# A change to a kernel

A Trainium2 kernel in raw Bass for eight cores. Each change is traced through the code before it is run; then its result is given, and at the end why.

## The inputs

From the reference program:

~~~python
D_MODEL = 1024
BATCH = 8
SEQ = 2048
DEPTH = 2
N_META = 16
BLOCK = 128
META_PAD = BLOCK - N_META
HEAD_DIM = 64
ROPE_THETA = 10000.0
NORM_EPS = 1e-6
NEG_INF = -1e30
SWA_HEADS = D_MODEL // (2 * HEAD_DIM)
SWA_KV_HEADS = SWA_HEADS // 4
SWA_GROUP = SWA_HEADS // SWA_KV_HEADS
SWA_WINDOW = 128
SWA_WIDTH = SWA_HEADS * HEAD_DIM
SWA_KV_WIDTH = SWA_KV_HEADS * HEAD_DIM
CONV_CHANNELS = D_MODEL // 2
CONV_WIDTH = 31
CONV_LN_EPS = 1e-5
SB_HEADS = D_MODEL // HEAD_DIM
SB_WIDTH = SB_HEADS * HEAD_DIM
AB_SPLITS = (SWA_WIDTH, SWA_KV_WIDTH, SWA_KV_WIDTH, SWA_WIDTH, 2 * CONV_CHANNELS, CONV_CHANNELS)
AB_IN = sum(AB_SPLITS)
AB_MIX = SWA_WIDTH + CONV_CHANNELS
SB_SPLITS = (SB_WIDTH, SB_WIDTH, SB_WIDTH, SB_WIDTH)
SB_IN = sum(SB_SPLITS)
N_EVEN = (DEPTH + 1) // 2
N_ODD = DEPTH // 2
def setup_inputs(seed: int = 0) -> dict:
    key = jax.random.key(seed)
    ks = jax.random.split(key, 16)
    f32 = jnp.float32
    nrm = lambda k, s: jax.random.normal(k, s, dtype=f32)
    return {
        "x": nrm(ks[0], (BATCH, SEQ, D_MODEL)),
        "meta_tokens": nrm(ks[1], (N_META, D_MODEL)),
        "ab_pre_norm": 1.0 + 0.05 * nrm(ks[2], (N_EVEN, D_MODEL)),
        "ab_w_in": nrm(ks[3], (N_EVEN, D_MODEL, AB_IN)) * D_MODEL ** -0.5,
        "ab_sinks": nrm(ks[4], (N_EVEN, SWA_HEADS)),
        "ab_conv_w": nrm(ks[5], (N_EVEN, CONV_WIDTH, CONV_CHANNELS)) * CONV_WIDTH ** -0.5,
        "ab_conv_b": 0.02 * nrm(ks[6], (N_EVEN, CONV_CHANNELS)),
        "ab_conv_ln_g": 1.0 + 0.05 * nrm(ks[7], (N_EVEN, CONV_CHANNELS)),
        "ab_conv_ln_b": 0.02 * nrm(ks[8], (N_EVEN, CONV_CHANNELS)),
        "ab_w_pw2": nrm(ks[9], (N_EVEN, CONV_CHANNELS, CONV_CHANNELS)) * CONV_CHANNELS ** -0.5,
        "ab_w_out": nrm(ks[10], (N_EVEN, AB_MIX, D_MODEL)) * AB_MIX ** -0.5,
        "ab_post_norm": 1.0 + 0.05 * nrm(ks[11], (N_EVEN, D_MODEL)),
        "sb_pre_norm": 1.0 + 0.05 * nrm(ks[12], (N_ODD, D_MODEL)),
        "sb_w_in": nrm(ks[13], (N_ODD, D_MODEL, SB_IN)) * D_MODEL ** -0.5,
        "sb_w_out": nrm(ks[14], (N_ODD, SB_WIDTH, D_MODEL)) * SB_WIDTH ** -0.5,
        "sb_post_norm": 1.0 + 0.05 * nrm(ks[15], (N_ODD, D_MODEL)),
    }
~~~

## The kernel

This version passes the check below. Parts that the changes do not touch are left out, as marked.

~~~python
import numpy as np
from contextlib import ExitStack
import concourse.bass as bass
import concourse.mybir as mybir
from concourse.bass_utils import run_bass_kernel_spmd
F32 = mybir.dt.float32
BF16 = mybir.dt.bfloat16
AF = mybir.ActivationFunctionType
ALU = mybir.AluOpType
D = 1024
T = 2176
NB = 17
PAD = 112
SEQ = 2048
NEG = -240000.0
NEG_SB = -30000.0
NOC = 22
W0C = NOC * 128
EPS = 1e-6
C_K, C_V, C_Q, C_GLU, C_GA, C_GB = 0, 1, 2, 6, 14, 18
W0_PARTS = [(0, 2), (2, 6), (6, 10), (10, 14), (14, 18), (18, 22)]
K_ID, K_TRI, K_COMP, K_ONES, K_ONE, K_ID32 = 0, 128, 256, 384, 512, 576
K_SBM = 608
NCB = K_SBM + 512
D_L0M = NCB
NCD = NCB + 256
V_GPRE0, V_GPRE1, V_CW, V_CB, V_LNG, V_LNB = 0, 8, 16, 16 + 128, 16 + 132, 16 + 136
V_META1, V_META0, V_SINK = 156, 157, 158
NVEC = 162
R_GPOST0, R_GPOST1 = 0, 1024
NROW = 2048
class Engine:
    def __init__(self, e):
        self.e = e
        self.seen = {}
    def wait_ge(self, sem, value):
        if value > self.seen.get(sem.name, 0):
            self.seen[sem.name] = value
            self.e.wait_ge(sem, value)
class Arena:
    def __init__(self, ap, nwords):
        self.ap = ap
        self.n = nwords
        self.off = 0
    def f32(self, n):
        assert self.off + n <= self.n, ('SBUF arena overflow', self.off, n, self.n)
        a = self.ap[:, self.off:self.off + n]
        self.off += n
        return a
    def bf16(self, n):
        w = (n + 1) // 2
        return self.f32(w).bitcast(BF16)
    def mark(self):
        return self.off
    def reset(self, m):
        self.off = m
CH = [(0, 4), (4, 4), (8, 4), (12, 3), (15, 2)]
NCH = len(CH)
NT = [1, 2] + [3] * 15
SC = [sum(NT[:n]) for n in range(NB + 1)]
CHUNK_OF = [c for c, (_, nb) in enumerate(CH) for _ in range(nb)]
LAST_MAIN = NCH - 2
def lo_of(c):
    return PAD if c == 0 else 0
def slot_conv(c):
    return 3 * CH[c][1]
def slot_ln(c):
    return 3 * CH[c][1] + 4
def slot_pw(c):
    return 3 * CH[c][1] + 8
def slot_out(c):
    return 3 * CH[c][1] + 12
STEPS = [(j, m) for j in range(8) for m in range(j + 1, -1, -1)]
NS = len(STEPS)
CARRY = [sum(1 for _, m in STEPS[:i] if m > 0) for i in range(NS + 1)]
GROUPS = ([('g', n) for n in range(3)] + [('q', n) for n in range(3)] + [('k', n) for n in range(3)] + [('v', m) for m in range(7)]
          + [('v', 7), ('g', 3), ('q', 3), ('k', 3), ('k', 4), ('v', 8)])
NG = len(GROUPS)
NEARLY = 16
UNITS = [(k, hf) for k, (kind, n) in enumerate(GROUPS) for hf in ((0, 1) if kind in 'gq' or (kind == 'k' and n < 4) else (2,))]
UNIT0 = 2
GATES_EV = 18
def col0(i):
    j, m = STEPS[i]
    return 128 if m == j + 1 else 0
def carried(g):
    return CARRY[NS] * (g // NS) + CARRY[g % NS]
def blocks_of(k):
    kind, n = GROUPS[k]
    return {'g': 4 * n + 5, 'q': 4 * n + 5, 'k': min(4 * n + 4, NB), 'v': min(2 * n + 2, NB)}[kind]
def nslots(it):
    if it < 0:
        return 30
    return slot_out(it) + 2 * CH[it][1] if it < NCH else 11
# ... lines 95 to 122 left out
MAIN = {it: main_items(it) for it in range(-1, NCH + 1)}
def ahead(it, s, d):
    return [i for kind, i in (MAIN[it][s + d] if s + d < len(MAIN[it]) else []) if kind == 'T']
def in_slot(it, s, kind, i):
    return 0 <= s < len(MAIN[it]) and (kind, i) in MAIN[it][s]
def out_blocks(it, s):
    found = []
    for c, t in ((it - 1, s + nslots(it - 1)), (it, s)):
        if 0 <= c < NCH:
            for k in range(CH[c][1]):
                off = t - slot_out(c) - 2 * k
                if 0 <= off <= 9:
                    found.append((c, k, off))
    return found
OUT_BANKS = [(6, 7), (2, 3), (4, 5), (6, 7)]
ITS = [(it, s) for it in range(-1, NCH + 1) for s in range(nslots(it))]
MAIN_BANK = {}
for _it, _s in ITS:
    for _k, _off in [(k, off) for c, k, off in out_blocks(_it, _s) if off == 6]:
        MAIN_BANK[_it, _s, 'T1', _k] = len(MAIN_BANK) % 2
    for _kind, _i in MAIN[_it][_s]:
        MAIN_BANK[_it, _s, _kind, _i] = len(MAIN_BANK) % 2
def build():
    nc = bass.Bass('TRN2', target_bir_lowering=False, dynamic_dma_scratch_size=4096)
    dt = lambda name, shape, kind='ExternalInput': nc.dram_tensor(name, shape, F32, kind=kind).ap()
# ... lines 148 to 160 left out
    x1d = nc.dram_tensor('x1d', [3, 128, 8, 512], BF16, kind='Internal').ap()
    w0_r = w0_d.rearrange('(k p) n -> p k n', p=128)
    rope3 = rope_d.rearrange('p (k n) -> p k n', k=2)
    with ExitStack() as st:
        NW = 56220
        arena_t = st.enter_context(nc.sbuf_tensor('arena', [128, NW], F32))
        ps = st.enter_context(nc.psum_tensor('ps', [128, 4096], F32))
        A = Arena(arena_t, NW)
        def sem(name):
            return st.enter_context(nc.semaphore(name))
        def bank(i):
            return ps[:, i * 512:(i + 1) * 512]
        def bankbf(i):
            return ps[:, i * 512:(i + 1) * 512].bitcast(BF16)
        cst = A.bf16(NCB)
        vecs = A.f32(NVEC)
        rows = A.f32(D)
# ... lines 178 to 180 left out
        ors = A.f32(33)
# ... lines 182 to 234 left out
        mixT1 = A.bf16(8 * SEQ).rearrange('p (k n) -> p k n', k=8)
        qT1s.append(A.bf16(SEQ))
        kT1s.append(A.bf16(9 * 256).rearrange('p (m r k) -> p m r k', m=9, r=2))
        v1s.append(A.bf16(9 * 256).rearrange('p (m r d) -> p m r d', m=9, r=2))
        gT1 = A.bf16(SEQ)
        e_sb = [A.f32(1024).rearrange('p (s r q) -> p s r q', s=2, r=2) for _ in range(4)]
        sx = [A.f32(512).rearrange('p (s q) -> p s q', s=2) for _ in range(2)]
        sp = [A.bf16(512).rearrange('p (s q) -> p s q', s=2) for _ in range(2)]
        a_sb = [A.bf16(1024).rearrange('p (s r q) -> p s r q', s=2, r=2) for _ in range(3)]
        wout1 = A.bf16(8 * D).rearrange('p (k n) -> p k n', k=8)
        hr1 = [A.f32(D) for _ in range(4)]
        ptmp1 = [A.f32(512) for _ in range(2)]
        junk1 = A.bf16(D)
        d_cst, d_mask, d_vecs, d_rows, d_cs = sem('d_cst'), sem('d_mask'), sem('d_vecs'), sem('d_rows'), sem('d_cs')
        d_w0 = [sem('d_w0_%d' % i) for i in range(len(W0_PARTS))]
        d_wpw2, d_wout0, d_wout1, d_out = sem('d_wpw2'), sem('d_wout0'), sem('d_wout1'), sem('d_out')
        d_w1 = [sem('d_w1_%d' % i) for i in range(2)]
        d_xin = [sem('d_xin%d' % i) for i in range(2)]
        d_hl = [sem('d_hl%d' % i) for i in range(3)]
        d_hs = [sem('d_hs%d' % i) for i in range(3)]
        d_us = sem('d_us')
        d_x1s = [sem('d_x1s%d' % i) for i in range(2)]
        d_x1l = [sem('d_x1l%d' % i) for i in range(3)]
        d_hr = [sem('d_hr%d' % i) for i in range(4)]
# ... lines 259 to 266 left out
                                                           sem('s_ln'), sem('s_r'), sem('s_mixa'))
        s_cv, s_y, s_st, s_mean, s_msq, s_var, s_lnv, s_rstd, s_zc, s_z = (
            sem('s_cv'), sem('s_y'), sem('s_st'), sem('s_mean'), sem('s_msq'), sem('s_var'), sem('s_lnv'), sem('s_rstd'),
            sem('s_zc'), sem('s_z'))
        s_cact, s_pw, s_mixc = sem('s_cact'), sem('s_pw'), sem('s_mixc')
        s_op, s_osq, s_oss, s_ome, s_ors, s_oe, s_hadd = (sem('s_op'), sem('s_osq'), sem('s_oss'), sem('s_ome'), sem('s_ors'),
                                                          sem('s_oe'), sem('s_hadd'))
        s_sq1, s_me1, s_rs1, s_xs1, s_xT1, s_xn1 = (sem('s_sq1'), sem('s_me1'), sem('s_rs1'), sem('s_xs1'), sem('s_xT1'),
                                                    sem('s_xn1'))
        s_pj, s_ev, s_gate = sem('s_pj'), sem('s_ev'), sem('s_gate')
        s_pad = sem('s_pad')
        s_z1, s_e, s_t, s_s, s_sp, s_P, s_cy, s_X, s_a, s_o, s_mix = (
            sem('s_z1'), sem('s_e'), sem('s_t'), sem('s_s'), sem('s_sp'), sem('s_P'), sem('s_cy'), sem('s_X'), sem('s_a'),
            sem('s_o'), sem('s_mix'))
        def dims(c):
            b0, nb = CH[c]
            return b0, nb, lo_of(c), nb * 128
        def sync_program(e):
            sp_ = Engine(e)
            def load_x(b):
                if b == 0:
                    sp_.wait_ge(s_zx, 1)
                    e.dma_start(out=xin[0][PAD:128, :], in_=meta_d).then_inc(d_xin[0], 16)
                elif b < NB:
                    sp_.wait_ge(s_xs, b - 1)
                    e.dma_start(out=xin[b % 2], in_=x_d[(b - 1) * 128:b * 128, :]).then_inc(d_xin[b % 2], 16)
            def load_residual(b):
                if b == 0:
                    sp_.wait_ge(s_zh, 1)
                    e.dma_start(out=hres[0][PAD:128, :], in_=meta_d).then_inc(d_hl[0], 16)
                else:
                    sp_.wait_ge(s_xs1, b - 2)
                    sp_.wait_ge(d_hs[b % 3], 16 * (b // 3))
                    e.dma_start(out=hres[b % 3], in_=x_d[(b - 1) * 128:b * 128, :]).then_inc(d_hl[b % 3], 16)
            def load_tables(c):
                b0, nb, lo, nt = dims(c)
                sp_.wait_ge(s_rope, 5 * c)
                e.dma_start(out=cs[:, :, 0:nt], in_=rope3[:, :, b0 * 128:b0 * 128 + nt]).then_inc(d_cs, 16)
            def shift_copies(c):
                b0, nb, lo, nt = dims(c)
                sp_.wait_ge(s_u, 4 * c + 4)
                sp_.wait_ge(s_halo, c + 1)
                sp_.wait_ge(s_cv, 4 * c)
                for s in range(4):
                    for q in range(4):
                        e.dma_start(out=ustack[32 * s:32 * s + 32, q:16:4, 0:nt - lo + 28],
                                    in_=ubuf[32 * q:32 * q + 32, :, s:s + nt - lo + 28]).then_inc(d_us, 16)
# ... lines 314 to 316 left out
            load_tables(0)
            e.dma_start(out=rows, in_=rows_d[:, R_GPOST0:R_GPOST0 + D]).then_inc(d_rows, 16)
            for it, s in ITS:
                for b in ahead(it, s, 0):
# ... lines 321 to 325 left out
                for c, k, off in out_blocks(it, s):
# ... lines 327 to 329 left out
                    if off == 3:
                        sp_.wait_ge(s_hadd, 2 * b + 2)
                        e.dma_start(out=hd[b * 128:(b + 1) * 128, :], in_=hres[b % 3]).then_inc(d_hs[b % 3], 16)
                    if off == 7 and b < 12:
                        sp_.wait_ge(s_xn1, b + 1)
                        e.dma_start(out=x1d[b // 4][:, :, b % 4 * 128:b % 4 * 128 + 128],
                                    in_=x1s[b % 2].rearrange('p (k n) -> p k n', k=8)).then_inc(d_x1s[b % 2], 16)
                if (it, s) == (NCH - 1, 0):
                    sp_.wait_ge(s_pgb, 4 * NCH)
                    sp_.wait_ge(d_x1s[0], 16 * 6)
                    sp_.wait_ge(d_x1s[1], 16 * 6)
                    for t in range(3):
                        e.dma_start(out=xnT1[:, :, 512 * t:512 * t + 512], in_=x1d[t]).then_inc(d_x1l[t], 16)
            sp_.wait_ge(s_oe, 2 * NB)
            e.dma_start(out=rows, in_=rows_d[:, R_GPOST1:R_GPOST1 + D]).then_inc(d_rows, 16)
            sp_.wait_ge(s_xn1, NB)
            for i in range(3):
                sp_.wait_ge(d_hs[i], 16 * len(range(i, NB, 3)))
            for b in range(1, NB + 4):
                if b >= 5:
                    sp_.wait_ge(s_hadd, 2 * NB + 2 * (b - 4))
                    e.dma_start(out=out_d[(b - 5) * 128:(b - 4) * 128, :], in_=hr1[b % 4]).then_inc(d_out, 16)
                if b < NB:
                    if b >= 5:
                        sp_.wait_ge(d_out, 16 * (b - 4))
                    e.dma_start(out=hr1[b % 4], in_=hd[b * 128:(b + 1) * 128, :]).then_inc(d_hr[b % 4], 16)
            sp_.wait_ge(d_out, 16 * (NB - 1))
        def pool_program(e):
            po = Engine(e)
            e.dma_start(out=cst, in_=cst_d[:, 0:NCB]).then_inc(d_cst, 16)
# ... lines 360 to 367 left out
            e.dma_start(out=wout0, in_=wout0_d.rearrange('(k p) n -> p k n', p=128)).then_inc(d_wout0, 16)
            po.wait_ge(s_mh, 1)
            def inverse_rms(b):
                po.wait_ge(s_sq, b + 1)
                e.tensor_scalar(out=rs0[:, b:b + 1], in0=ss0[:, b:b + 1], scalar1=EPS, scalar2=None, op0=ALU.add).then_inc(s_me, 1)
                po.wait_ge(s_me, b + 1)
                e.tensor_tensor(out=rs0[:, b:b + 1], in0=rs0[:, b:b + 1], in1=mhalf, op=ALU.pow).then_inc(s_rs, 1)
            def inverse_rms_out(n):
                po.wait_ge(s_osq, 2 * n + 2)
                e.tensor_tensor(out=osum[:, n:n + 1], in0=ostat[:, 2 * n:2 * n + 1], in1=ostat[:, 2 * n + 1:2 * n + 2],
                                op=ALU.add).then_inc(s_oss, 1)
                po.wait_ge(s_oss, n + 1)
                e.tensor_scalar(out=osum[:, n:n + 1], in0=osum[:, n:n + 1], scalar1=EPS, scalar2=None, op0=ALU.add).then_inc(s_ome, 1)
                po.wait_ge(s_ome, n + 1)
                e.tensor_tensor(out=ors[:, n:n + 1], in0=osum[:, n:n + 1], in1=mhalf, op=ALU.pow).then_inc(s_ors, 1)
            def mix_attention(n):
                c = CHUNK_OF[n]
                b0, nb, lo, nt = dims(c)
                q0 = lo if n == 0 else 0
                w = 128 - q0
                bi = n - b0
                po.wait_ge(s_og, n + 1)
                po.wait_ge(s_r, n + 1)
                po.wait_ge(s_op, 2 * b0)
                e.tensor_tensor(out=mixT[:, 0:4, bi * 128 + q0:bi * 128 + 128],
                                in0=og[:, 0:4 * w].rearrange('p (i q) -> p i q', i=4),
                                in1=den[:, 0:4 * w].rearrange('p (i q) -> p i q', i=4), op=ALU.mult).then_inc(s_mixa, 1)
            inverse_rms(0)
            inverse_rms(1)
            for it, s in ITS:
# ... lines 398 to 407 left out
                for c, k, off in out_blocks(it, s):
# ... lines 409 to 417 left out
                    if off == 4:
                        po.wait_ge(s_sq1, b + 1)
                        e.tensor_scalar(out=rs1[:, b:b + 1], in0=ss1[:, b:b + 1], scalar1=EPS, scalar2=None,
                                        op0=ALU.add).then_inc(s_me1, 1)
                        po.wait_ge(s_me1, b + 1)
                        e.tensor_tensor(out=rs1[:, b:b + 1], in0=rs1[:, b:b + 1], in1=mhalf, op=ALU.pow).then_inc(s_rs1, 1)
                for kind, i in MAIN[it][s]:
                    c = it + 1
                    if kind in 'kq':
                        b0, nb, lo, nt = dims(c)
                        r = 5 * c + (0 if kind == 'k' else i + 1)
                        po.wait_ge(s_rope, r + 1)
                        if kind == 'k':
                            dst = kT[:, b0 * 128 + lo:b0 * 128 + nt]
                        else:
                            po.wait_ge(s_sc, SC[CH[c - 2][0] + CH[c - 2][1]] if c >= 2 else 0)
                            dst = qTs[c % 2][:, i, lo:nt]
                        e.tensor_tensor(out=dst, in0=ropeA[:, 0:nt - lo], in1=ropeB[:, 0:nt - lo], op=ALU.add).then_inc(s_radd, 1)
                for b in ahead(it, s, 2):
                    inverse_rms(b)
                if (it, s) == (NCH - 1, 0):
                    po.wait_ge(s_pgb, 4 * NCH)
                    po.wait_ge(s_xs, NB)
                    for c in range(2):
                        e.dma_start(out=w1b[c], in_=w1_d[c].rearrange('(k p) n -> p k n', p=128)).then_inc(d_w1[c % 2], 16)
                    e.memset(kT1s[0][:, 8, :, 64:128], 0.0).then_inc(s_pad, 1)
                    e.memset(v1s[0][:, 8, :, :], 0.0).then_inc(s_pad, 1)
            po.wait_ge(s_xn1, NB)
            po.wait_ge(s_hadd, 2 * NB)
            e.memset(kT1s[1][:, 8, :, 64:128], 0.0).then_inc(s_pad, 1)
            e.memset(v1s[1][:, 8, :, :], 0.0).then_inc(s_pad, 1)
            for i in range(3):
                po.wait_ge(d_hs[i], 16 * len(range(i, NB, 3)))
            e.dma_start(out=wout1, in_=wout1_d.rearrange('(k p) n -> p k n', p=128)).then_inc(d_wout1, 16)
            def pair_sum(g):
                c0 = col0(g % NS)
                po.wait_ge(s_t, g + 1)
                po.wait_ge(s_sp, g - 1)
                e.tensor_tensor(out=sx[g % 2][:, :, c0:256], in0=e_sb[g % 4][:, :, 0, c0:256], in1=e_sb[g % 4][:, :, 1, c0:256],
                                op=ALU.add).then_inc(s_s, 1)
            for g in range(8 * NS):
                pair_sum(g)
                if g % NS == UNIT0 + len(UNITS) and g // NS < 6:
                    c = g // NS + 2
                    po.wait_ge(s_pj, NG * c)
                    e.dma_start(out=w1b[c % 2], in_=w1_d[c].rearrange('(k p) n -> p k n', p=128)).then_inc(d_w1[c % 2], 16)
            for b in range(1, NB):
                inverse_rms_out(NB + b - 1)
                for half in range(2):
                    po.wait_ge(d_hr[b % 4], 16 * ((b - 1) // 4 + 1))
                    po.wait_ge(s_oe, 2 * (NB + b - 1) + half + 1)
                    hs = hr1[b % 4][:, half * 512:(half + 1) * 512]
                    e.tensor_tensor(out=hs, in0=hs, in1=ptmp1[half], op=ALU.add).then_inc(s_hadd, 1)
        def pe_program(e):
            pe = Engine(e)
            freed = []
            def rotate():
                if len(freed) >= 2:
                    s, v = freed[-2]
                    pe.wait_ge(s, v)
                return len(freed) % 2
            def transposes(src, bk):
                for kc in range(8):
                    m_ = e.transpose(out=bankbf(bk)[:, kc * 128:(kc + 1) * 128], in_=src[:, kc * 128:(kc + 1) * 128], identity=ident)
                return m_
            def proj(c, bk, oc):
                b0, nb, lo, nt = dims(c)
                pe.wait_ge(s_xn, b0 + nb)
                for i, (a, z) in enumerate(W0_PARTS):
                    if a <= oc < z:
                        pe.wait_ge(d_w0[i], 16)
                for kc in range(8):
                    m_ = e.matmul(out=bank(bk)[:, 0:nt - lo], lhsT=w0[:, kc, oc * 128:(oc + 1) * 128],
                                  rhs=xnTs[c % 2][:, kc, lo:nt], start=kc == 0, stop=kc == 7)
                return m_
# ... lines 493 to 583 left out
            def statistics(c, i):
                lo, nt = dims(c)[2:]
                pe.wait_ge(s_y, 8 * c + 2 * i + 2)
                if i == 0:
                    n = CH[c][0] + CH[c][1]
                    pe.wait_ge(s_den, n)
                    pe.wait_ge(s_og, n)
                e.matmul(out=bank(6)[:, 0:nt - lo], lhsT=ones512, rhs=ybf[i % 2][:, 0:nt - lo], start=i == 0, stop=i == 3)
                e.matmul(out=bank(7)[:, 0:nt - lo], lhsT=ones512, rhs=ysq[i % 2][:, 0:nt - lo], start=i == 0,
                         stop=i == 3).then_inc(s_st, 1)
            def convolution(c, i):
                b0, nb, lo, nt = dims(c)
                pe.wait_ge(d_us, 256 * (c + 1))
                pe.wait_ge(s_cw, 16)
                pe.wait_ge(s_p, SC[b0 + nb])
                for t in range(8):
                    for q in range(4):
                        m_ = e.matmul(out=bank(2 + i)[32 * q:32 * q + 32, 0:nt - lo], lhsT=cw[:, 4 * i + q, t, :],
                                      rhs=ustack[:, 4 * i + q, 4 * t:4 * t + nt - lo], start=t == 0, stop=t == 7,
                                      skip_group_check=True)
                m_.then_inc(s_cv, 1)
            def second_pointwise(c, oc):
                lo, nt = dims(c)[2:]
                pe.wait_ge(d_wpw2, 16)
                pe.wait_ge(s_zc, 4 * c + 4)
                for kc in range(4):
                    pe.wait_ge(s_cact, 4 * c + kc + 1)
                    m_ = e.matmul(out=bank(2 + oc)[:, 0:nt - lo], lhsT=wpw2[:, kc, oc * 128:(oc + 1) * 128], rhs=cact[:, kc, 0:nt - lo],
                                  start=kc == 0, stop=kc == 3)
                m_.then_inc(s_pw, 1)
# ... lines 614 to 628 left out
            def project(c, k, hf, bk):
                kind, n = GROUPS[k]
                pe.wait_ge(d_w1[c % 2], 16 * (c // 2 + 1))
                if c == 0:
                    for t in range(3):
                        pe.wait_ge(d_x1l[t], 16 if blocks_of(k) > 4 * t else 0)
                    pe.wait_ge(s_xn1, blocks_of(k) if blocks_of(k) > 12 else 0)
                if kind == 'v':
                    nk = 128 if n < 8 else 64
                    for r in range(2):
                        for kc in range(8):
                            m_ = e.matmul(out=bank(bk)[0:nk, r * 128:(r + 1) * 128],
                                          lhsT=xnT1[:, kc, 256 * n + r:256 * n + 2 * nk:2], rhs=w1b[c % 2][:, kc, 256:384],
                                          start=kc == 0, stop=kc == 7)
                    m_.then_inc(s_pj, 1)
                    return
                col, b0, nb = {'q': (0, 1 + 4 * n, 4), 'k': (128, 4 * n, 4 if n < 4 else 1), 'g': (384, 1 + 4 * n, 4)}[kind]
                for kc in [range(0, 4), range(4, 8), range(8)][hf]:
                    m_ = e.matmul(out=bank(bk)[:, 0:128 * nb], lhsT=w1b[c % 2][:, kc, col:col + 128], rhs=xnT1[:, kc, b0 * 128:(b0 + nb) * 128],
                                  start=kc == 0, stop=kc == 7)
                if hf != 0:
                    m_.then_inc(s_pj, 1)
# ... lines 651 to 673 left out
            def scores(g):
# ... lines 675 to 677 left out
                pe.wait_ge(s_ev, NG * (c + 1))
                pe.wait_ge(s_e, g - 1)
                for r in range(2):
                    for s in range(2):
# ... lines 682 to 693 left out
            def sums(g):
                i = g % NS
                j, m = STEPS[i]
                c0 = col0(i)
                pe.wait_ge(s_sp, g + 1)
                if m == j + 1:
                    pe.wait_ge(s_X, g)
                e.matmul(out=Pb[:, :, c0:256], lhsT=tri, rhs=sp[g % 2][:, :, c0:256], start=m == j + 1, stop=m == 0,
                         skip_group_check=True).then_inc(s_P, 1)
            def carry(g):
                i = g % NS
                c0 = col0(i)
                if STEPS[i][1] > 0:
                    pe.wait_ge(s_X, g + 1)
                    e.matmul(out=Pb[:, :, c0:256], lhsT=comp, rhs=sp[g % 2][:, :, c0:256], start=False, stop=False,
                             skip_group_check=True).then_inc(s_cy, 1)
            def weighted(g):
                c, i = g // NS, g % NS
                j, m = STEPS[i]
                c0 = col0(i)
                pe.wait_ge(s_a, g + 1)
                if m == j + 1:
                    pe.wait_ge(s_mix, 8 * c + j)
                for r in range(2):
                    for s in range(2):
                        m_ = e.matmul(out=bank(6)[s * 64:(s + 1) * 64, c0:256], lhsT=v1s[c % 2][:, m, r, s * 64:(s + 1) * 64],
                                      rhs=a_sb[g % 3][:, s, r, c0:256], start=m == j + 1 and r == 0, stop=m == 0 and r == 1,
                                      skip_group_check=True)
                m_.then_inc(s_o, 1)
            pe.wait_ge(s_pad, 4)
            pe.wait_ge(s_oe, 2 * NB)
            for g in range(3):
                scores(g)
            for g in range(8 * NS):
                c, i = g // NS, g % NS
                sums(g)
                if g + 3 < 8 * NS:
                    scores(g + 3)
                if c < 7 and 0 <= i - UNIT0 < len(UNITS):
                    k, hf = UNITS[i - UNIT0]
                    if hf != 1:
                        pe.wait_ge(s_ev, NG * (c + 1) + k)
                    project(c + 1, k, hf, 7)
                if g >= 1:
                    weighted(g - 1)
                carry(g)
            weighted(8 * NS - 1)
            pe.wait_ge(d_wout1, 16)
            for b in range(1, NB):
                for half in range(2):
                    u = 2 * (b - 1) + half
                    pe.wait_ge(s_mix, 64)
                    if u >= 4:
                        pe.wait_ge(s_oe, 2 * NB + u - 3)
                    for c in range(8):
                        m = e.matmul(out=bank(u % 4), lhsT=mixT1[:, c, (b - 1) * 128:b * 128],
                                     rhs=wout1[:, c, half * 512:(half + 1) * 512], start=c == 0, stop=c == 7)
                    m.then_inc(s_op, 1)
        def act_program(e):
            ac = Engine(e)
            squared = [(s_sq, 0)]
            def square(b):
                ac.wait_ge(*squared[-1])
                squared.append((s_sq, b + 1))
                ac.wait_ge(d_xin[b % 2], 16 * (b // 2 + 1))
                e.activation(out=junk, in_=xin[b % 2], func=AF.Square, scale=1.0 / 32.0, accum_out=ss0[:, b:b + 1]).then_inc(s_sq, 1)
            def out_square(n, half, bk, junk_):
                ac.wait_ge(s_op, 2 * n + half + 1)
                ac.wait_ge(*squared[-1])
                squared.append((s_osq, 2 * n + half + 1))
                e.activation(out=junk_[:, half * 512:(half + 1) * 512], in_=bank(bk), func=AF.Square, scale=1.0 / 32.0,
                             accum_out=ostat[:, 2 * n + half:2 * n + half + 1]).then_inc(s_osq, 1)
            def probabilities(n, ti):
                w = 16 if n == 0 else 128
                b0_bank = 4 if n >= 2 and ti == 1 else 2
                bias = vecs[:, V_META0:V_META0 + 1] if ti == NT[n] - 1 else 0.0
                ac.wait_ge(s_sc, SC[n] + ti + 1)
                ac.wait_ge(s_av, n)
                e.activation(out=pT[ti][:, :, 0:4 * w],
                             in_=ps[:, 512 * b0_bank:512 * b0_bank + 1024].rearrange('p (g q) -> p g q', g=2)[:, :, 0:4 * w],
                             func=AF.Exp, scale=0.125, bias=bias).then_inc(s_p, 1)
            def reciprocal(n):
                w = 16 if n == 0 else 128
                ac.wait_ge(s_den, n + 1)
                e.activation(out=den[:, 0:4 * w], in_=den[:, 0:4 * w], func=AF.Ln).then_inc(s_ln, 1)
                ac.wait_ge(s_ln, n + 1)
                e.activation(out=den[:, 0:4 * w], in_=den[:, 0:4 * w], func=AF.Exp, scale=-1.0).then_inc(s_r, 1)
            def conv_out(c, i):
                lo, nt = dims(c)[2:]
                ac.wait_ge(s_cv, 4 * c + i + 1)
                ac.wait_ge(s_st, 4 * c + i - 1)
                bias = vecs[:, V_CB + i:V_CB + i + 1]
                e.activation(out=ybf[i % 2][:, 0:nt - lo], in_=bank(2 + i)[:, 0:nt - lo], func=AF.Identity, bias=bias).then_inc(s_y, 1)
                e.activation(out=ysq[i % 2][:, 0:nt - lo], in_=bank(2 + i)[:, 0:nt - lo], func=AF.Square, bias=bias).then_inc(s_y, 1)
            def norm_of_conv(c):
                n = dims(c)[3] - dims(c)[2]
                ac.wait_ge(s_st, 4 * c + 4)
                ac.wait_ge(s_z, 4 * c)
                e.activation(out=var_sb[:, 0:n], in_=bank(6)[:, 0:n], func=AF.Square).then_inc(s_msq, 1)
                e.activation(out=mean_sb[:, 0:n], in_=bank(6)[:, 0:n], func=AF.Copy).then_inc(s_mean, 1)
                ac.wait_ge(s_var, c + 1)
                e.activation(out=var_sb[:, 0:n], in_=var_sb[:, 0:n], func=AF.Ln, bias=1e-5).then_inc(s_lnv, 1)
                ac.wait_ge(s_lnv, c + 1)
                e.activation(out=var_sb[:, 0:n], in_=var_sb[:, 0:n], func=AF.Exp, scale=-0.5).then_inc(s_rstd, 1)
            def conv_act(c, i):
                n = dims(c)[3] - dims(c)[2]
                ac.wait_ge(s_z, 4 * c + i + 1)
                ac.wait_ge(s_pw, 4 * c)
                e.activation(out=cact[:, i, 0:n], in_=zn[i % 2][:, 0:n], func=AF.Silu, scale=vecs[:, V_LNG + i:V_LNG + i + 1],
                             bias=vecs[:, V_LNB + i:V_LNB + i + 1]).then_inc(s_cact, 1)
# ... lines 804 to 830 left out
            for it, s in ITS:
# ... lines 832 to 855 left out
                for c, k, off in out_blocks(it, s):
# ... lines 857 to 859 left out
                    if off == 4:
                        ac.wait_ge(s_hadd, 2 * b + 2)
                        ac.wait_ge(*squared[-1])
                        squared.append((s_sq1, b + 1))
# ... lines 864 to 869 left out
            def gates(c):
                ac.wait_ge(s_ev, NG * c + GATES_EV)
                ac.wait_ge(s_mix, 8 * c)
                e.activation(out=gT1, in_=graw, func=AF.Silu).then_inc(s_gate, 1)
            def expo(g):
                i = g % NS
                c0 = col0(i)
                ac.wait_ge(s_z1, g + 1)
                ac.wait_ge(s_a, g - 3)
                zs = ps[:, 1024 * (g % 2):1024 * (g % 2) + 1024].rearrange('p (s r q) -> p s r q', s=2, r=2)
                bias = vecs[:, V_META1:V_META1 + 1] if STEPS[i][1] == 0 else 0.0
                e.activation(out=e_sb[g % 4][:, :, :, c0:256], in_=zs[:, :, :, c0:256], func=AF.Exp, bias=bias).then_inc(s_e, 1)
            def logs(g):
                c0 = col0(g % NS)
                ac.wait_ge(s_s, g + 1)
                ac.wait_ge(s_P, g - 1)
                ac.wait_ge(s_cy, carried(g - 1) if g >= 1 else 0)
                e.activation(out=sp[g % 2][:, :, c0:256], in_=sx[g % 2][:, :, c0:256], func=AF.Ln, bias=1.0).then_inc(s_sp, 1)
            def expo_sums(g):
                c0 = col0(g % NS)
                ac.wait_ge(s_P, g + 1)
                ac.wait_ge(s_a, g)
                e.activation(out=bank(5).rearrange('p (s q) -> p s q', s=2)[:, :, c0:256],
                             in_=bank(4).rearrange('p (s q) -> p s q', s=2)[:, :, c0:256], func=AF.Exp, scale=-1.0).then_inc(s_X, 1)
            gates(0)
            expo(0)
            expo(1)
            for g in range(8 * NS):
                logs(g)
                if g + 2 < 8 * NS:
                    expo(g + 2)
                expo_sums(g)
                if g % NS == 0 and g > 0:
                    gates(g // NS)
            for b in range(1, NB):
                for half in range(2):
                    out_square(NB + b - 1, half, (2 * (b - 1) + half) % 4, junk1)
        def dve_program(e):
            dv = Engine(e)
            def scale_block(b):
                dv.wait_ge(s_rs, b + 1)
                dv.wait_ge(s_xT, b - 1)
                e.tensor_scalar(out=xs[b % 2], in0=xin[b % 2], scalar1=rs0[:, b:b + 1], scalar2=None, op0=ALU.mult).then_inc(s_xs, 1)
            def scale_out(n, banks, ptmp_):
                dv.wait_ge(s_ors, n + 1)
                dv.wait_ge(d_rows, 16 if n < NB else 32)
                for half in range(2):
                    dv.wait_ge(s_hadd, 2 * n - 1 + half)
                    e.scalar_tensor_tensor(out=ptmp_[half], in0=bank(banks[half]), scalar=ors[:, n:n + 1],
                                           in1=rows[:, half * 512:(half + 1) * 512], op0=ALU.mult, op1=ALU.mult).then_inc(s_oe, 1)
            def attended(n):
                c = CHUNK_OF[n]
                q0 = PAD if n == 0 else 0
                w = 128 - q0
                bi = n - CH[c][0]
# ... lines 925 to 929 left out
                e.tensor_tensor(out=den[:, 0:4 * w].rearrange('p (i q) -> p i q', i=4),
                                in0=bank(7)[:, 0:4 * w].rearrange('p (i q) -> p i q', i=4),
                                in1=esink.unsqueeze(2).to_broadcast([128, 4, w]), op=ALU.add).then_inc(s_den, 1)
                e.tensor_tensor(out=og[:, 0:4 * w].rearrange('p (i q) -> p i q', i=4),
                                in0=bank(6)[:, 0:4 * w].rearrange('p (i q) -> p i q', i=4),
                                in1=gaT[:, :, bi * 128 + q0:bi * 128 + 128], op=ALU.mult).then_inc(s_og, 1)
            def centre(c, i):
                n = dims(c)[3] - dims(c)[2]
                dv.wait_ge(s_mean, c + 1)
                dv.wait_ge(s_cact, 4 * c + i - 1)
                dv.wait_ge(s_radd, 5 * min(c + 2, NCH))
                e.scalar_tensor_tensor(out=zn[i % 2][:, 0:n], in0=bank(2 + i)[:, 0:n], scalar=vecs[:, V_CB + i:V_CB + i + 1],
                                       in1=mean_sb[:, 0:n], op0=ALU.add, op1=ALU.subtract).then_inc(s_zc, 1)
            def scale_conv(c, i):
                n = dims(c)[3] - dims(c)[2]
                dv.wait_ge(s_rstd, c + 1)
                dv.wait_ge(s_zc, 4 * c + i + 1)
                e.tensor_tensor(out=zn[i % 2][:, 0:n], in0=zn[i % 2][:, 0:n], in1=var_sb[:, 0:n], op=ALU.mult).then_inc(s_z, 1)
            def rotary(c, r, bk):
                n = dims(c)[3] - dims(c)[2]
                lo = lo_of(c)
                dv.wait_ge(d_cs, 16 * (c + 1))
                dv.wait_ge(s_radd, 5 * c + r)
                dv.wait_ge(s_cact, 4 * (c - 1) if c >= 2 else 0)
                e.tensor_tensor(out=ropeA[:, 0:n], in0=bank(bk)[:, 0:n], in1=cs[:, 0, lo:lo + n], op=ALU.mult)
                for q in range(4):
                    src = 32 * (q ^ 1)
                    m_ = e.tensor_tensor(out=ropeB[32 * q:32 * q + 32, 0:n], in0=bank(bk)[src:src + 32, 0:n],
                                         in1=cs[src:src + 32, 1, lo:lo + n], op=ALU.mult)
                m_.then_inc(s_rope, 1)
            def gained(dst, bk, gcol):
                return e.tensor_tensor(out=dst, in0=bankbf(bk).rearrange('p (k n) -> p k n', k=8),
                                       in1=vecs[:, gcol:gcol + 8].unsqueeze(2).to_broadcast([128, 8, 128]), op=ALU.mult)
            def evict(c, k, bk):
                kind, n = GROUPS[k]
                st_ = c % 2
                dv.wait_ge(s_pj, NG * c + k + 1)
                dv.wait_ge(s_o, NS * (c - 1))
                if kind == 'g':
                    dv.wait_ge(s_gate, c)
                    m_ = e.tensor_copy(out=graw[:, 512 * n:512 * n + 512], in_=bank(bk))
                elif kind == 'q':
                    m_ = e.tensor_scalar(out=qT1s[st_][:, 512 * n:512 * n + 512], in0=bank(bk), scalar1=0.125, scalar2=None, op0=ALU.mult)
                elif kind == 'k' and n < 4:
                    m_ = e.tensor_copy(out=kT1s[st_][:, 2 * n:2 * n + 2, :, :], in_=bank(bk).rearrange('p (m k r) -> p m r k', m=2, r=2))
                elif kind == 'k':
                    m_ = e.tensor_copy(out=kT1s[st_][:, 8, :, 0:64], in_=bank(bk)[:, 0:128].rearrange('p (k r) -> p r k', r=2))
                else:
                    nk = 128 if n < 8 else 64
                    dv.wait_ge(s_pad, 2 + 2 * st_ if n == 8 else 0)
                    m_ = e.tensor_copy(out=v1s[st_][0:nk, n, :, :], in_=bank(bk)[0:nk, 0:256].rearrange('p (r d) -> p r d', r=2))
                m_.then_inc(s_ev, 1)
# ... lines 982 to 1014 left out
            for it, s in ITS:
                if 0 <= it < NCH:
# ... lines 1017 to 1034 left out
                    elif slot_pw(it) <= s < slot_out(it):
# ... lines 1036 to 1039 left out
                        e.tensor_tensor(out=mixT[:, 4 + oc, lo:nt], in0=bank(2 + oc)[:, 0:nt - lo], in1=gbT[:, oc, lo:nt],
                                        op=ALU.mult).then_inc(s_mixc, 1)
                for c, k, off in reversed(out_blocks(it, s)):
                    b = CH[c][0] + k
                    if off == 2:
                        scale_out(b, OUT_BANKS[k], ptmp)
                    if off == 5:
                        dv.wait_ge(s_rs1, b + 1)
                        dv.wait_ge(s_xT1, b - 1)
                        e.tensor_scalar(out=xs1[b % 2], in0=hres[b % 3], scalar1=rs1[:, b:b + 1], scalar2=None,
                                        op0=ALU.mult).then_inc(s_xs1, 1)
                    if off == 6:
                        dv.wait_ge(s_xT1, b + 1)
# ... lines 1053 to 1063 left out
            dv.wait_ge(s_xn1, NB)
            dv.wait_ge(s_hadd, 2 * NB)
            def product(g):
                c0 = col0(g % NS)
                dv.wait_ge(s_e, g + 1)
                eb = e_sb[g % 4]
                e.scalar_tensor_tensor(out=eb[:, :, 1, c0:256], in0=eb[:, :, 0, c0:256], scalar=1.0, in1=eb[:, :, 1, c0:256],
                                       op0=ALU.add, op1=ALU.mult).then_inc(s_t, 1)
            def weights(g):
                c0 = col0(g % NS)
                dv.wait_ge(s_t, g + 1)
                dv.wait_ge(s_X, g + 1)
                dv.wait_ge(s_o, g - 2)
                X = bank(5).rearrange('p (s q) -> p s q', s=2)[:, :, c0:256]
                e.tensor_tensor(out=a_sb[g % 3][:, :, :, c0:256], in0=e_sb[g % 4][:, :, :, c0:256],
                                in1=X.unsqueeze(2).to_broadcast([128, 2, 2, 256 - c0]), op=ALU.mult).then_inc(s_a, 1)
            def gated(c, j):
                dv.wait_ge(s_o, NS * c + STEPS.index((j, 0)) + 1)
                dv.wait_ge(s_gate, c + 1)
                e.tensor_tensor(out=mixT1[:, c, 256 * j:256 * j + 256], in0=bank(6)[:, 0:256], in1=gT1[:, 256 * j:256 * j + 256],
                                op=ALU.mult).then_inc(s_mix, 1)
            product(0)
            product(1)
            for g in range(8 * NS):
                c, i = g // NS, g % NS
                if g + 2 < 8 * NS:
                    product(g + 2)
                if g >= 1 and STEPS[(g - 1) % NS][1] == 0:
                    gated((g - 1) // NS, STEPS[(g - 1) % NS][0])
                weights(g)
                if c < 7 and 0 <= i - UNIT0 < len(UNITS) and UNITS[i - UNIT0][1] != 0:
                    evict(c + 1, UNITS[i - UNIT0][0], 7)
            gated(7, 7)
            for b in range(1, NB):
                u = 2 * (b - 1)
                scale_out(NB + b - 1, (u % 4, u % 4 + 1), ptmp1)
        with nc.Block() as block:
            block.tensor(pe_program)
            block.scalar(act_program)
            block.vector(dve_program)
            block.gpsimd(pool_program)
            block.sync(sync_program)
    return nc
def _consts():
    c = np.zeros((128, NCD), np.float32)
# ... lines 1109 to 1122 left out
def _rope_tables():
    p = np.arange(128)
    d = p % 64
    i = d % 32
    inv = (10000.0 ** (-(i.astype(np.float32)) / np.float32(32.0))).astype(np.float32)
    pos = np.maximum(np.arange(T) - PAD, 0).astype(np.float32)
    ang = (pos[None, :] * inv[:, None]).astype(np.float32)
    cos = np.cos(ang).astype(np.float32)
    sin = np.sin(ang).astype(np.float32)
    sgn = np.where(d < 32, 1.0, -1.0).astype(np.float32)[:, None]
    return np.ascontiguousarray(np.concatenate([cos, sin * sgn], axis=1).astype(np.float32))
def _pair_heads(w):
    wh = w.reshape(w.shape[0], 8, 64)
    return np.concatenate([wh[:, [i, 4 + i], :].reshape(w.shape[0], 128) for i in range(4)], axis=1)
def _layout_w0(w_in):
    q, k, v, ga, glu, gb = np.split(w_in, [512, 640, 768, 1280, 2304], axis=1)
    a, b = glu[:, :512], glu[:, 512:]
    turn = np.concatenate([x[:, i * 128:(i + 1) * 128] for i in range(4) for x in (b, a)], axis=1)
    return np.ascontiguousarray(np.concatenate([k, v, _pair_heads(q), turn, _pair_heads(ga), gb], axis=1).astype(np.float32))
def _layout_wout0(w):
    return np.ascontiguousarray(np.concatenate([_pair_heads(w[:512].T).T, w[512:]], axis=0).astype(np.float32))
def _layout_w1(w_in):
    q, k, v, g = np.split(w_in, 4, axis=1)
    out = np.empty((8, D, 512), np.float32)
    for c in range(8):
        sl = slice(c * 128, (c + 1) * 128)
        out[c] = np.concatenate([q[:, sl], k[:, sl], v[:, sl], g[:, sl]], axis=1)
    return out
def _fm(vec, nchunk):
    return np.ascontiguousarray(np.asarray(vec, np.float32).reshape(nchunk, 128).T)
def _conv_taps(w):
    w32 = np.zeros((32, 512), np.float32)
    w32[:31] = w
    return w32.reshape(8, 4, 16, 32).transpose(1, 3, 2, 0).reshape(128, 128)
_NC_CACHE = {}
# ... lines 1158 to 1172 left out
    rows = np.zeros((128, NROW), np.float32)
# ... lines 1174 to 1187 left out
~~~

## The check

Each version is built for the chip and then run in the instruction-level simulator with its race detector on. The run must end, and the outputs must be finite and agree with the reference within bounds. A version can fail by a data race, a semaphore race, a deadlock, NaN or inf, wrong values, a read of memory that it has not written, or a refusal by the build. The simulator fills memory that was never written with NaN and refuses most reads of bytes that still belong to an earlier tile.

## Change 1, to the kernel above

~~~diff
--- before.py
+++ after.py
@@ -134,6 +134,11 @@
                 if 0 <= off <= 9:
                     found.append((c, k, off))
     return found
+OUT_STEP = []
+for _u in range(32):
+    OUT_STEP.append(max(STEPS.index((_u // 4, 0)) + 2, OUT_STEP[-1] + 1 if OUT_STEP else 0))
+def out_bank(u):
+    return 7 if OUT_STEP[u] < NS else u % 4
 OUT_BANKS = [(6, 7), (2, 3), (4, 5), (6, 7)]
 ITS = [(it, s) for it in range(-1, NCH + 1) for s in range(nslots(it))]
 MAIN_BANK = {}
@@ -243,7 +248,7 @@
         a_sb = [A.bf16(1024).rearrange('p (s r q) -> p s r q', s=2, r=2) for _ in range(3)]
         wout1 = A.bf16(8 * D).rearrange('p (k n) -> p k n', k=8)
         hr1 = [A.f32(D) for _ in range(4)]
-        ptmp1 = [A.f32(512) for _ in range(2)]
+        yg = [A.f32(512) for _ in range(4)]
         junk1 = A.bf16(D)
         d_cst, d_mask, d_vecs, d_rows, d_cs = sem('d_cst'), sem('d_mask'), sem('d_vecs'), sem('d_rows'), sem('d_cs')
         d_w0 = [sem('d_w0_%d' % i) for i in range(len(W0_PARTS))]
@@ -273,6 +278,7 @@
                                                           sem('s_oe'), sem('s_hadd'))
         s_sq1, s_me1, s_rs1, s_xs1, s_xT1, s_xn1 = (sem('s_sq1'), sem('s_me1'), sem('s_rs1'), sem('s_xs1'), sem('s_xT1'),
                                                     sem('s_xn1'))
+        s_yg, s_yr = sem('s_yg'), sem('s_yr')
         s_pj, s_ev, s_gate = sem('s_pj'), sem('s_ev'), sem('s_gate')
         s_pad = sem('s_pad')
         s_z1, s_e, s_t, s_s, s_sp, s_P, s_cy, s_X, s_a, s_o, s_mix = (
@@ -347,7 +353,7 @@
                 sp_.wait_ge(d_hs[i], 16 * len(range(i, NB, 3)))
             for b in range(1, NB + 4):
                 if b >= 5:
-                    sp_.wait_ge(s_hadd, 2 * NB + 2 * (b - 4))
+                    sp_.wait_ge(s_yr, 2 * (b - 4))
                     e.dma_start(out=out_d[(b - 5) * 128:(b - 4) * 128, :], in_=hr1[b % 4]).then_inc(d_out, 16)
                 if b < NB:
                     if b >= 5:
@@ -461,13 +467,11 @@
                     c = g // NS + 2
                     po.wait_ge(s_pj, NG * c)
                     e.dma_start(out=w1b[c % 2], in_=w1_d[c].rearrange('(k p) n -> p k n', p=128)).then_inc(d_w1[c % 2], 16)
+                if g // NS == 7 and g % NS - 1 in OUT_STEP and OUT_STEP.index(g % NS - 1) % 2 == 1:
+                    inverse_rms_out(NB + OUT_STEP.index(g % NS - 1) // 2)
             for b in range(1, NB):
-                inverse_rms_out(NB + b - 1)
-                for half in range(2):
-                    po.wait_ge(d_hr[b % 4], 16 * ((b - 1) // 4 + 1))
-                    po.wait_ge(s_oe, 2 * (NB + b - 1) + half + 1)
-                    hs = hr1[b % 4][:, half * 512:(half + 1) * 512]
-                    e.tensor_tensor(out=hs, in0=hs, in1=ptmp1[half], op=ALU.add).then_inc(s_hadd, 1)
+                if OUT_STEP[2 * b - 1] >= NS - 1:
+                    inverse_rms_out(NB + b - 1)
         def pe_program(e):
             pe = Engine(e)
             freed = []
@@ -720,6 +724,19 @@
                                       rhs=a_sb[g % 3][:, s, r, c0:256], start=m == j + 1 and r == 0, stop=m == 0 and r == 1,
                                       skip_group_check=True)
                 m_.then_inc(s_o, 1)
+            def output1(u):
+                b, half = u // 2 + 1, u % 2
+                pe.wait_ge(d_wout1, 16)
+                pe.wait_ge(s_mix, 56 + u // 4 + 1)
+                if out_bank(u) == 7:
+                    pe.wait_ge(s_ev, NG * 8)
+                    pe.wait_ge(s_yg, u)
+                else:
+                    pe.wait_ge(s_e, 8 * NS)
+                for c in range(8):
+                    m_ = e.matmul(out=bank(out_bank(u)), lhsT=mixT1[:, c, (b - 1) * 128:b * 128],
+                                  rhs=wout1[:, c, half * 512:(half + 1) * 512], start=c == 0, stop=c == 7)
+                m_.then_inc(s_op, 1)
             pe.wait_ge(s_pad, 4)
             pe.wait_ge(s_oe, 2 * NB)
             for g in range(3):
@@ -734,21 +751,15 @@
                     if hf != 1:
                         pe.wait_ge(s_ev, NG * (c + 1) + k)
                     project(c + 1, k, hf, 7)
+                if c == 7 and i in OUT_STEP:
+                    output1(OUT_STEP.index(i))
                 if g >= 1:
                     weighted(g - 1)
                 carry(g)
             weighted(8 * NS - 1)
-            pe.wait_ge(d_wout1, 16)
-            for b in range(1, NB):
-                for half in range(2):
-                    u = 2 * (b - 1) + half
-                    pe.wait_ge(s_mix, 64)
-                    if u >= 4:
-                        pe.wait_ge(s_oe, 2 * NB + u - 3)
-                    for c in range(8):
-                        m = e.matmul(out=bank(u % 4), lhsT=mixT1[:, c, (b - 1) * 128:b * 128],
-                                     rhs=wout1[:, c, half * 512:(half + 1) * 512], start=c == 0, stop=c == 7)
-                    m.then_inc(s_op, 1)
+            for u in range(32):
+                if OUT_STEP[u] >= NS:
+                    output1(u)
         def act_program(e):
             ac = Engine(e)
             squared = [(s_sq, 0)]
@@ -901,9 +912,12 @@
                 expo_sums(g)
                 if g % NS == 0 and g > 0:
                     gates(g // NS)
-            for b in range(1, NB):
-                for half in range(2):
-                    out_square(NB + b - 1, half, (2 * (b - 1) + half) % 4, junk1)
+                if g // NS == 7 and g % NS in OUT_STEP:
+                    u = OUT_STEP.index(g % NS)
+                    out_square(NB + u // 2, u % 2, 7, junk1)
+            for u in range(32):
+                if OUT_STEP[u] >= NS:
+                    out_square(NB + u // 2, u % 2, out_bank(u), junk1)
         def dve_program(e):
             dv = Engine(e)
             def scale_block(b):
@@ -912,7 +926,7 @@
                 e.tensor_scalar(out=xs[b % 2], in0=xin[b % 2], scalar1=rs0[:, b:b + 1], scalar2=None, op0=ALU.mult).then_inc(s_xs, 1)
             def scale_out(n, banks, ptmp_):
                 dv.wait_ge(s_ors, n + 1)
-                dv.wait_ge(d_rows, 16 if n < NB else 32)
+                dv.wait_ge(d_rows, 16)
                 for half in range(2):
                     dv.wait_ge(s_hadd, 2 * n - 1 + half)
                     e.scalar_tensor_tensor(out=ptmp_[half], in0=bank(banks[half]), scalar=ors[:, n:n + 1],
@@ -1082,6 +1096,22 @@
                 dv.wait_ge(s_gate, c + 1)
                 e.tensor_tensor(out=mixT1[:, c, 256 * j:256 * j + 256], in0=bank(6)[:, 0:256], in1=gT1[:, 256 * j:256 * j + 256],
                                 op=ALU.mult).then_inc(s_mix, 1)
+            def gained_output(u):
+                half = u % 2
+                dv.wait_ge(d_rows, 32)
+                dv.wait_ge(s_osq, 2 * NB + u + 1)
+                dv.wait_ge(s_yr, u - 3)
+                e.tensor_tensor(out=yg[u % 4], in0=bank(out_bank(u)), in1=rows[:, half * 512:(half + 1) * 512],
+                                op=ALU.mult).then_inc(s_yg, 1)
+            def finished_output(b):
+                dv.wait_ge(s_ors, NB + b)
+                dv.wait_ge(d_hr[b % 4], 16 * ((b - 1) // 4 + 1))
+                for half in range(2):
+                    u = 2 * (b - 1) + half
+                    dv.wait_ge(s_yg, u + 1)
+                    hs = hr1[b % 4][:, half * 512:(half + 1) * 512]
+                    e.scalar_tensor_tensor(out=hs, in0=yg[u % 4], scalar=ors[:, NB + b - 1:NB + b], in1=hs, op0=ALU.mult,
+                                           op1=ALU.add).then_inc(s_yr, 1)
             product(0)
             product(1)
             for g in range(8 * NS):
@@ -1093,10 +1123,16 @@
                 weights(g)
                 if c < 7 and 0 <= i - UNIT0 < len(UNITS) and UNITS[i - UNIT0][1] != 0:
                     evict(c + 1, UNITS[i - UNIT0][0], 7)
+                if c == 7 and i in OUT_STEP:
+                    gained_output(OUT_STEP.index(i))
+                if c == 7 and i - 2 in OUT_STEP and OUT_STEP.index(i - 2) % 2 == 1:
+                    finished_output(OUT_STEP.index(i - 2) // 2 + 1)
             gated(7, 7)
-            for b in range(1, NB):
-                u = 2 * (b - 1)
-                scale_out(NB + b - 1, (u % 4, u % 4 + 1), ptmp1)
+            for u in range(32):
+                if OUT_STEP[u] >= NS:
+                    gained_output(u)
+                    if u % 2 == 1:
+                        finished_output(u // 2 + 1)
         with nc.Block() as block:
             block.tensor(pe_program)
             block.scalar(act_program)
~~~

### Trace

1. Hunks in order.
 - `OUT_STEP`, `out_bank`: module-level schedule over 32 output half-tiles, giving bank 7 or `u % 4`.
 - `ptmp1` (2×512 words) becomes `yg` (4×512 words), and `junk1` moves by 1024 words.
 - `s_yg` and `s_yr` are new semaphores.
 - Sync: stores of `hr1` now wait on `s_yr`.
 - Pool: `inverse_rms_out` moves into the last head pair, and the residual add goes.
 - PE: `output1(u)` replaces the final loop.
 - ACT: `out_square` is placed at the same steps.
 - DVE: `scale_out` always waits for 16 on `d_rows`; `gained_output` and `finished_output` are new.

2. Schedule by hand. `STEPS` has 2+3+...+9 = 44 entries, so `NS` = 44. The indices of (j, 0) are 1, 4, 8, 13, 19, 26, 34, 43. `OUT_STEP` is therefore:
 - u0..u15: 3 to 18 without a gap (4+2=6 loses to 7, 8+2=10 to 11, and 13+2=15 is exact)
 - u16..19: 21-24
 - u20..23: 28-31
 - u24..27: 36-39
 - u28..31: 45-48

 The steps are distinct, so `.index` is unambiguous. `out_bank` is 7 for u<28 and 0..3 for u = 28..31. Each u is emitted exactly once: in the loop for steps below 44, otherwise in the tail.

3. Space. Growth is 1024 words, or 4 KiB per partition, in an arena whose earlier allocations and resets are left out. The total cannot be formed. Summing the printed layer-1 buffers with estimates for the unseen ones gives about 50,000 of 56,220 words, so nothing printed shows an overflow. `hr1` and `wout1` do not move.

4. Is `mixT1` ready when `output1` reads it? Unit u reads columns (u//2)*128, which lie inside j = u//4. The wait is `pe.wait_ge(s_mix, 56 + u // 4 + 1)`. Pairs 0 to 6 contribute 56, and `gated(7, j)` adds j+1. For u=0 the value is 57. `gated(7,0)` runs in DVE trip 2, after `s_o` reaches 44·7+2 from `weighted` of step 1, which PE issues in trip 2. `output1(0)` is issued in trip 3. For u=16, `gated(7,4)` runs in trip 20 and the output in 21. For u=28, the value 64 comes from `gated(7, 7)`, after the loop's `weighted(8 * NS - 1)`. Data and progress both hold. `wout1` is covered by `d_wout1`.

5. Bank 7. Could `output1(0)` overwrite a projection not yet evicted? `pe.wait_ge(s_ev, NG * 8)` requires all evictions, the last of them during c=6, and `project` runs only for c<7. For u=1 and later, `pe.wait_ge(s_yg, u)` requires `gained_output(u-1)` to be complete. That in turn waited `s_osq` ≥ 2·17+u, so ACT's read is complete too. ACT and DVE never read the bank together, because DVE waits on `s_osq` for the same u. The Trainium skill's PSUM page makes an unordered pair of engines on one bank a collision; here the order is PE, ACT, DVE, PE. Does `start` in bank 7 disturb open groups? That page says the clear covers only the bank of the output, and the open groups are in banks 4 and 6. Closed.

6. Banks 0..3 in the tail. `scores` wrote them earlier on PE, and `expo` read them. `pe.wait_ge(s_e, 8 * NS)` means every `expo` finished. Each bank then serves one unit, so no reuse wait is needed, and removing the `s_oe` wait loses nothing.

7. Does ACT's `out_square` match? It waits `s_op` ≥ 2(17+u//2)+u%2+1 = 34+u+1. Layer 0 leaves `s_op` at 34 and `output1` adds one per unit in order of u. Its bank argument is 7 in the loop and `out_bank(u)` in the tail. The `squared` chain keeps `junk1` writes ordered.

8. Deadlock, trip 3 of c=7. ACT issues `logs(3)`, `expo(5)`, `expo_sums(3)`, then `out_square(0)`. PE issues `sums(3)`, `scores(6)`, then `output1(0)`. `sums(3)` needs `logs(3)`, `expo_sums(3)` needs `sums(3)`, and `out_square(0)` needs `output1(0)`, whose `gated(7,0)` belongs to DVE trip 2. `scores(6)` shows a wait for `s_e` at 5, which `expo(4)` in ACT trip 2 meets; part of `scores` is left out, but its place before `output1` is unchanged. DVE trip 3 runs `product(5)`, `weights(3)`, `gained_output(0)`, and the last needs `out_square(0)`. PE's `weighted(2)` needs only DVE trip 2. No cycle.
 In trip 4, `output1(1)` needs `s_yg` 1, from DVE trip 3. Across gaps, u=16 in trip 21 needs `s_yg` 16 from trip 18.

9. Pool. In trip i with i-1 = `OUT_STEP` of an odd u, it calls `inverse_rms_out(17 + u//2)`, waiting `s_osq` ≥ 34+u+1. For u=1 that is trip 5, after `pair_sum`, and it needs ACT trip 4. ACT trip 4 needs only `pair_sum(4)` and PE trip 4. u=27 falls at trip 40. The tail test `>= NS - 1` takes b=15 (46) and b=16 (48), while b=14 (39) is excluded. So n runs 17..32 in order, once each, and `s_oss`, `s_ome` and `s_ors` keep their counts of n+1.

10. `finished_output(b)` waits `s_ors` ≥ 17+b, which is n+1 for n = 16+b, and reads `ors[:, 16+b:17+b]`; the last column is 32 of 33. For b=1 it is in DVE trip 6 and needs Pool trip 5, which needs `product(5)` from DVE trip 3 and ACT trip 4. For b=14 it is trip 41, within 44. Tail calls cover b=15 and 16.

11. Does `gained_output` wait for itself? `yg[u % 4]` is reused after `s_yr` ≥ u-3, on the same DVE queue. u=4 (trip 7) needs 1, and b=1 ran in trip 6. u=6 (trip 9) needs 3, and b=2 ran in trip 8. u=14 (trip 17) needs 11, and b=6 ran in trip 16. u=30 needs 27, and b=14 ran in trip 41. All precede it. The DVE read-after-write of `yg` is closed by `dv.wait_ge(s_yg, u + 1)`.

12. `hr1`. `d_hr[b % 4]` at 16·((b-1)//4+1) covers the load. Sync stores block b-4 after `s_yr` ≥ 2(b-4), then waits `d_out` before reloading. Loads 1 to 4 need no `s_yr`, so DVE's first `finished_output` can proceed. Load 5 needs `s_yr` 2, from b=1.

13. `rows`. The second load waits `s_oe` 34, all layer-0 `scale_out` calls; `gained_output` waits `d_rows` 32. The shortened wait of 16 serves only layer 0 now. No printed wait still asks for `s_hadd` or `s_oe` above 34.

14. Operands and values. `gained_output` has one PSUM tensor input; `finished_output` has SBUF inputs and a per-partition scalar. The result is (y·gain)·rinv + residual, the same product as before reassociated, in fp32.

15. Weighing. No fault was found. The riskiest access is PE's rewriting of bank 7 inside the attention pipeline, closed by `pe.wait_ge(s_yg, u)` together with DVE's `s_osq` wait. The remaining doubt is the unseen arena total and the hidden part of `scores`. The forecast is a pass.

Verdict before the run: it passes the check (chance of passing: 89 in 100).

### Result

The version passed the check. It also gave the right result on a Trainium2 chip.

## Why change 1 passed

A near version failed with a data race:

~~~text
PsumBankConflict: PSUM bank conflict (core 0): Activation READ(ps) and the earlier DVE READ(ps) both use PSUM bank 7, partitions 0-31, and nothing orders them: the earlier instruction is DVE instruction #1224 and engine Activation is only synchronized with DVE instructions through #1221.
Prior Instruction I-17222 : DVE TensorTensor out=[dt.float32@arena_set+48287:[[56220, 128], [1, 512]]] in=[dt.float32@ps_set+3584:[[4096, 128], [1, 512]], dt.float32@arena_set+722:[[56220, 128], [1, 512]]] op=AluOpType.mult  update:S[s_yg]++1
[cut]
~~~

From that version to this one:

~~~diff
--- before.py
+++ after.py
@@ -732,5 +732,4 @@
                     pe.wait_ge(s_ev, NG * 8)
                     pe.wait_ge(s_yg, u)
-                    pe.wait_ge(s_osq, 2 * NB + u)
                 else:
                     pe.wait_ge(s_e, 8 * NS)
@@ -1101,5 +1100,5 @@
                 half = u % 2
                 dv.wait_ge(d_rows, 32)
-                dv.wait_ge(s_op, 2 * NB + u + 1)
+                dv.wait_ge(s_osq, 2 * NB + u + 1)
                 dv.wait_ge(s_yr, u - 3)
                 e.tensor_tensor(out=yg[u % 4], in0=bank(out_bank(u)), in1=rows[:, half * 512:(half + 1) * 512],
~~~

In bank 7, ACT and DVE both read each output half-tile. ACT squares it in `out_square`, and DVE multiplies it by the gain row in `gained_output`. Ordering both reads after the matmul is not enough, because the two reads must also be ordered against each other.

The near version let DVE wait for `s_op` at `2 * NB + u + 1`, the same count that releases ACT's square. Its message names a DVE multiply from offset 3584 of `ps` (7 × 512, bank 7) that updates `s_yg`, so this is `gained_output`. The ACT partner is printed only as a read of `ps`. It must be `out_square` for the same u: no other ACT instruction of this layer reads bank 7, an earlier square is ordered before the matmul of u by the `s_osq` wait that `output1` then had, and a later square waits for a matmul that itself waits for `s_yg`.

Here `dv.wait_ge(s_osq, 2 * NB + u + 1)` makes DVE start after that square has finished. The order is PE, ACT, DVE, and then PE again through `pe.wait_ge(s_yg, u)`. That last wait now also implies the square of unit u-1, so the dropped `pe.wait_ge(s_osq, 2 * NB + u)` is redundant.

The rule comes from the message and from the PSUM page of the Trainium skill, which counts reads against reads as a collision. The page measured that hazard on trn2. The near version on a chip: not run.

The trace in hindsight. The forecast was right. Step 5 decided it, with "DVE waits on `s_osq` for the same u".

Step 9 is false in "ACT trip 4 needs only `pair_sum(4)` and PE trip 4". `expo_sums(4)` also waits for `s_a`, met by `weights(3)` in DVE trip 3, and `expo(6)` waits for `s_a` too. Those precede, so no cycle follows. Step 4 is false in "the loop's `weighted(8 * NS - 1)`": that call follows the loop, whose last is `weighted(8 * NS - 2)`. Step 4 is also loose in "adds j+1": each `gated` call adds one to `s_mix`, and j+1 is the last pair's total once `gated(7, j)` has run.

Step 3's total of about 50,000 words was an estimate, and step 8 rested partly on left-out lines of `scores`. The clean build and run settle both doubts for this version.

To carry over. When an output tile in one PSUM bank is read by both ACT and DVE, check for a wait that orders the two reads against each other, not only each of them after the matmul.
